# A change to a kernel

A Trainium2 kernel in raw Bass. Each change is traced through the code before it is run; then its result is given, and at the end why.

## The inputs

From the reference program:

~~~python
D_MODEL = 1024
BATCH = 1
SEQ = 128
DEPTH = 2
DEC_BATCH = 1
DEC_SEQ = 512
PAST_LEN = 128
GRID_W = 64
D_MIX = D_MODEL
SSD_WIDTH = D_MIX // 2
SSD_HEAD_DIM = 64
SSD_HEADS = SSD_WIDTH // SSD_HEAD_DIM
SSD_GROUPS = 2
SSD_STATE = 64
SSD_CONV = 5
SSD_CHUNK = 128
SSD_XBC = SSD_WIDTH + 2 * SSD_GROUPS * SSD_STATE
MLA_WIDTH = D_MIX - SSD_WIDTH
MLA_V_DIM = 64
MLA_HEADS = MLA_WIDTH // MLA_V_DIM
MLA_NOPE_DIM = 64
MLA_ROPE_DIM = 32
MLA_Q_RANK = 384
MLA_KV_RANK = 256
ROPE_THETA = 10000.0
Q_BLOCK = 128
D_FF = 2816
N_EXPERTS = 8
TOP_K = 2
D_FF_EXPERT = 1408
N_DENSE_LAYERS = (DEPTH + 1) // 2
N_MOE_LAYERS = DEPTH // 2
N_MOD = 6
EPS = 1e-6
IN_COLS = SSD_WIDTH + SSD_XBC + 2 * SSD_HEADS + MLA_Q_RANK + MLA_KV_RANK + MLA_ROPE_DIM
kernel_name = "hybrid_ssd_mla_prefix_diffusion_step"
~~~

The reference program's inputs, by name, type and shape:

~~~text
x_prompt: float32 [1, 128, 1024]
x_sample: float32 [1, 512, 1024]
cache_ckv: float32 [1, 2, 128, 256]
cache_krope: float32 [1, 2, 128, 32]
state_ssm: float32 [1, 2, 2, 8, 64, 64]
c: float32 [1, 1024]
c_ctx: float32 [1024]
w_mod: float32 [2, 1024, 6144]
b_mod: float32 [2, 6144]
norm_pre_mix: float32 [2, 1024]
norm_post_mix: float32 [2, 1024]
norm_pre_ffn: float32 [2, 1024]
norm_post_ffn: float32 [2, 1024]
w_in: float32 [2, 1024, 1968]
conv_w: float32 [2, 5, 768]
conv_b: float32 [2, 768]
dt_bias: float32 [2, 2, 8]
a_log: float32 [2, 2, 8]
d_skip: float32 [2, 8]
ssd_norm: float32 [2, 512]
q_norm: float32 [2, 384]
w_uq: float32 [2, 384, 768]
kv_norm: float32 [2, 256]
w_ukv: float32 [2, 256, 1024]
mla_norm: float32 [2, 512]
w_out: float32 [2, 1024, 1024]
ffn_w_gate: float32 [1, 1024, 2816]
ffn_w_up: float32 [1, 1024, 2816]
ffn_w_down: float32 [1, 2816, 1024]
moe_router: float32 [1, 1024, 8]
moe_w_gate: float32 [1, 8, 1024, 1408]
moe_w_up: float32 [1, 8, 1024, 1408]
moe_w_down: float32 [1, 8, 1408, 1024]
~~~

## The kernel

This version passes the check below. Parts that the changes do not touch are left out, as marked.

~~~python
from contextlib import ExitStack
import concourse.bass as bass
from concourse import mybir
F32 = mybir.dt.float32
F32R = mybir.dt.float32r
U32 = mybir.dt.uint32
ALU = mybir.AluOpType
ACT = mybir.ActivationFunctionType
AX_X = mybir.AxisListType.X
P = 128
D = 1024
KD = D // P
LAT = 512
CTX = 128
T = LAT + CTX
TB = T // P
LB = LAT // P
HT = T // 2
SEQ_OF = [0] * LB + [1]
SSDW, NH, HD, NG, NS = 512, 8, 64, 2, 64
# ... lines 21 to 24 left out
QR, KVR, ROPE, NOPE, VD = 384, 256, 32, 64, 64
# ... lines 26 to 35 left out
FE = 1408
FT = FE // P
NE = 8
# ... lines 39 to 41 left out
class Signal:
    def __init__(self, nc, ctx, name):
        self.sem = ctx.enter_context(nc.semaphore(name))
        self.base = 0
        self.sent = 0
    def up(self, n=1):
        self.sent += n
        return self.sem, n
    def at(self, n):
        return self.sem, self.base + n
    def close(self):
        self.base, self.sent = self.base + self.sent, 0
def insert_dim(ap, at, n):
    dims = [list(d) for d in ap.ap]
    dims.insert(at, [0, n])
    return bass.AP(tensor=ap.tensor, offset=ap.offset, ap=dims)
class Program:
    def __init__(self, nc, io, ctx):
        self.nc, self.io, self.ctx = nc, io, ctx
# ... lines 61 to 64 left out
        sb = self.sb
        self.psum = ctx.enter_context(nc.psum_tensor("psum", [P, 8, 512], F32))
        self.x = sb("x", [P, TB, D])
        self.ident = sb("ident", [P, P])
        self.ones = sb("ones", [P, P])
# ... lines 70 to 81 left out
    def sb(self, name, shape, dt=F32, ctx=None):
        return (ctx or self.ctx).enter_context(self.nc.sbuf_tensor(name, shape, dt))
    def sig(self, name):
        if name not in self.signals:
            self.signals[name] = self.free.pop() if self.free else Signal(self.nc, self.ctx, name)
        return self.signals[name]
# ... lines 88 to 95 left out
    def link(eng, ins):
        count[0] += 1
        ins.then_inc(*signal.up())
        eng.wait_ge(*signal.at(count[0]))
    return link
def stage_setup(p):
    nc, io = p.nc, p.io
    c_in = p.sig("c_in")
    consts, pool_chain, silu_done = p.sig("consts"), p.sig("pool_chain"), p.sig("silu_done")
    with nc.Block() as block:
        @block.sync
        def _(sp):
            with nc.allow_non_contiguous_dma(reason="2048 conditioning values, one per partition row"):
                sp.dma_start(p.silu_c[:, :, 0], io["c"].rearrange("o (k p) -> p (o k)", p=P)).then_inc(*c_in.up(16))
                sp.dma_start(p.silu_c[:, :, 1], io["c_ctx"].rearrange("(k p) -> p k", p=P)).then_inc(*c_in.up(16))
        @block.gpsimd
        def _(pool):
# ... lines 113 to 117 left out
            pool.affine_select(out=p.ident[:], in_=p.ident[:], compare_op=ALU.not_equal, fill=1.0, base=0,
                               pattern=[[-1, P]], channel_multiplier=1)
            for tile, fill in ((p.tri, 0.0), (p.far, FAR)):
                pool.affine_select(out=tile[:, 0], in_=tile[:, 0], compare_op=ALU.is_ge, fill=fill, base=0,
                                   pattern=[[1, P]], channel_multiplier=-1)
                last = pool.affine_select(out=tile[:, 1], in_=tile[:, 1], compare_op=ALU.is_ge, fill=fill, base=0,
                                          pattern=[[-1, P]], channel_multiplier=1)
            last.then_inc(*consts.up())
        @block.scalar
        def _(act):
            act.wait_ge(*c_in.at(32))
            act.activation(p.silu_c[:], p.silu_c[:], ACT.Silu).then_inc(*silu_done.up())
            act.wait_ge(*silu_done.at(1))
# ... lines 131 to 139 left out
        self.p, self.units, self.bank, self.ring = p, units, bank, ring
# ... lines 141 to 211 left out
def stage_first_modulation(p):
    nc, io = p.nc, p.io
    x_in, small, dve_c = p.sig("x_in"), p.sig("mod_small"), p.sig("dve_chain")
# ... lines 215 to 220 left out
            def _(sp):
                mod.load(sp)
            @block.scalar
            def _(act):
                with nc.allow_non_contiguous_dma(reason="bias and gains, feature-major"):
                    for l in range(2):
                        act.dma_start(p.b_mod[:, l], io["b_mod"][l].rearrange("(k p) -> p k", p=P)).then_inc(*small.up(16))
                        for j, name in enumerate(("norm_pre_mix", "norm_post_mix", "norm_pre_ffn", "norm_post_ffn")):
                            act.dma_start(p.gains[:, l, j], io[name][l].rearrange("(k p) -> p k", p=P)
                                          ).then_inc(*small.up(16))
                act.dma_start(p.x[:, 0:LB], io["x_sample"].rearrange("o (b p) d -> p (o b) d", p=P)).then_inc(*x_in.up(16))
                act.dma_start(p.x[:, LB], io["x_prompt"].rearrange("o p d -> p (o d)")).then_inc(*x_in.up(16))
                act.wait_ge(*x_in.at(32))
            @block.tensor
            def _(pe):
                pe.wait_ge(*wide_ready.at(1))
                for step in range(len(mod.steps)):
                    mod.on_tensor(pe, step)
# ... lines 239 to 251 left out
def stage_pre_norm(p, l, which, hT, split=None, weights=None, clear=None):
# ... lines 253 to 264 left out
                def _(sp):
                    for i in range(2):
                        weights.load(sp, i)
# ... lines 268 to 293 left out
            def _(pe):
                for b in range(TB):
                    pe.wait_ge(*xn.at(b + 1))
                    if b >= 4:
                        pe.wait_ge(*ev.at(b - 3))
                        pe.wait_ge(*far_ev.at(b - 3))
                    for k in range(KD):
                        last = pe.transpose(p.psum[:, 2 * (b % 4) + k // 4, (k % 4) * P:(k % 4 + 1) * P],
                                            xs[:, b % 2, k * P:(k + 1) * P], p.ident[:])
                    last.then_inc(*tr.up())
            @block.gpsimd
            def _(pool):
                if clear is not None:
                    pool.memset(clear, 0.0)
                if weights:
                    weights.first_split(pool)
                if split:
                    for b in range(TB):
                        pool.wait_ge(*far_hi.at(b + 1))
                        pool.tensor_tensor(of_block(split[1], b, far_), hf[:, b % 2, far_],
                                           of_block(split[0], b, far_).bitcast(F32), ALU.subtract).then_inc(*far_lo.up())
# ... lines 315 to 349 left out
        self.raw = raw_room[:, 0:2 * KD * self.WIDEST].rearrange("p (r c) -> p r c", r=2)
        self.hi = p.sb(f"win_hi{l}", [P, 2, KD * self.WIDEST], F32R, ctx=ctx)
        self.lo = p.sb(f"win_lo{l}", [P, 2, KD * self.WIDEST], F32R, ctx=ctx)
# ... lines 353 to 355 left out
        lo, hi = self.PIECES[i]
# ... lines 357 to 360 left out
        lo, hi = self.PIECES[i]
# ... lines 362 to 376 left out
def stage_in_proj(p, l, w, h_hi, h_lo, t):
    nc, io = p.nc, p.io
    mm, ev, pads, padded = p.sig("win_ps"), p.sig("win_evicted"), p.sig("win_pads"), p.sig("conv_padded")
# ... lines 380 to 411 left out
            def _(pool):
                pool.memset(pad[:, :, 0:2], 0.0)
                pool.memset(pad[:, :, 2 + LAT:6 + LAT], 0.0)
                pool.memset(pad[:, :, PADW - 2:PADW], 0.0).then_inc(*pads.up())
                for i in pieces[1:]:
                    w.split_lo(pool, i)
# ... lines 418 to 491 left out
def stage_ssd(p, l, t):
    nc, io = p.nc, p.io
# ... lines 494 to 507 left out
    with ExitStack() as own:
        def sb(name, shape):
            return p.sb(f"ssd_{name}{l}", shape, ctx=own)
# ... lines 511 to 541 left out
        with nc.Block() as block:
            @block.sync
            def _(sp):
                mod.load(sp)
                sp.wait_ge(*fin_out.at(1))
                for d in range(2):
                    for g in range(2):
                        sp.dma_start(io["new_ssm"][0, l, d, 4 * g:4 * g + 4].rearrange("(j h) q n -> (h q) j n", h=2),
                                     stl[:, d, :, g * NS:(g + 1) * NS]).then_inc(*fin_stored.up(16))
                sp.wait_ge(*fin_stored.at(64))
# ... lines 552 to 603 left out
            def _(pe):
# ... lines 605 to 643 left out
                for b in range(TB):
                    for g in range(NG):
                        part = slice(g * NS, (g + 1) * NS)
                        bank, col = (5 + g, b * P) if b < LB else (4 + 3 * g, 0)
# ... lines 648 to 666 left out
                for b in range(TB):
                    if b < LB:
                        if b >= 1:
                            pe.wait_ge(*inter_used.at(b))
                        for d in range(2):
                            for g in range(NG):
                                part = slice(g * NS, (g + 1) * NS)
# ... lines 674 to 692 left out
            def _(dve):
# ... lines 694 to 739 left out
                for g in range(NG):
                    part = slice(g * NS, (g + 1) * NS)
# ... lines 742 to 798 left out
def stage_attention(p, l, t, slots=None):
    nc, io = p.nc, p.io
# ... lines 801 to 811 left out
    with ExitStack() as own:
        def sb(name, shape):
            return p.sb(f"at_{name}{l}", shape, ctx=own)
# ... lines 815 to 841 left out
        with nc.Block() as block:
# ... lines 843 to 864 left out
            def _(pool):
                pool.memset(krt[:], 0.0).then_inc(*zeroed.up())
                if slots:
                    pool.memset(zeros[:], 0.0).then_inc(*zeroed.up())
# ... lines 869 to 991 left out
            def _(dve):
# ... lines 993 to 1007 left out
                dve.tensor_scalar(stat[:, 1], stat[:, 1], 1.0 / KVR, EPS, ALU.mult, ALU.add).then_inc(*mean.up())
# ... lines 1009 to 1012 left out
                for b in range(TB):
                    dve.scalar_tensor_tensor(out=ck[:, b], in0=ck[:, b], scalar=rstd[:, 1, b:b + 1], in1=kvrow[:],
                                             op0=ALU.mult, op1=ALU.mult)
                    dve.tensor_scalar(cq[:, b], cq[:, b], rstd[:, 0, b:b + 1], None, ALU.mult).then_inc(*kvn.up())
# ... lines 1017 to 1064 left out
                def largest(n):
# ... lines 1066 to 1072 left out
                    dve.tensor_scalar(m[:, 1:2], m[:, 0:1], -SCALE, None, ALU.mult).then_inc(*mx_ready.up())
                def take_block(b):
                    dve.wait_ge(*o_ps.at(NH * (b + 1)))
                    link(dve, dve.reciprocal(total[:, b % 2], total[:, b % 2]))
                    dve.tensor_tensor(o[:, b].rearrange("p (h c) -> p h c", h=NH),
                                      p.psum[:, 6].rearrange("p (h c) -> p h c", h=NH),
                                      total[:, b % 2].to_broadcast([P, NH, VD]), ALU.mult).then_inc(*o_ev.up())
# ... lines 1080 to 1104 left out
def gate_rows(p, pe, l, which, gr_ps, gr_ev, first_bank=0):
# ... lines 1106 to 1110 left out
def stage_out_proj(p, l, t):
    nc, io = p.nc, p.io
# ... lines 1113 to 1119 left out
    with ExitStack() as own:
        def sb(name, shape):
            return p.sb(f"op_{name}{l}", shape, ctx=own)
        quarter = D // 4
        raw = t["qkv_room"][:, 0:2 * KD * quarter].rearrange("p (r k c) -> p r k c", r=2, k=KD)
        w_hi, w_lo = (p.sb(f"op_w_{n}{l}", [P, 4, KD, quarter], F32R, ctx=own) for n in ("hi", "lo"))
# ... lines 1126 to 1130 left out
        y_hi, y_lo = (p.sb(f"op_y_{n}{l}", [P, 2, KD, P], F32R, ctx=own) for n in ("hi", "lo"))
        rows = sb("rows", [P, 2, D])
        upd = t["qkv_room"][:, 2 * KD * quarter:2 * KD * quarter + 2 * D].rearrange("p (r c) -> p r c", r=2)
        parts = (t["y_ssd"], t["o"])
        with nc.Block() as block:
            @block.sync
            def _(sp):
                with nc.allow_non_contiguous_dma(reason="one gain per partition"):
                    sp.dma_start(gain[:, 0:4], io["ssd_norm"][l].rearrange("(k p) -> p k", p=P)).then_inc(*small.up(16))
                    sp.dma_start(gain[:, 4:8], io["mla_norm"][l].rearrange("(k p) -> p k", p=P)).then_inc(*small.up(16))
                for i in range(4):
                    if i >= 2:
                        sp.wait_ge(*lo_done.at(i - 1))
                    sp.dma_start(raw[:, i % 2], io["w_out"][l, :, i * quarter:(i + 1) * quarter].rearrange(
                        "(k p) f -> p k f", p=P)).then_inc(*landed[i % 2].up(16))
            @block.gpsimd
            def _(pool):
                pool.wait_ge(*landed[0].at(16))
                pool.tensor_copy(w_hi[:, 0], raw[:, 0]).then_inc(*hi_done.up())
                for i in range(4):
                    pool.wait_ge(*hi_done.at(i + 1))
                    pool.tensor_tensor(w_lo[:, i], raw[:, i % 2], w_hi[:, i].bitcast(F32),
                                       ALU.subtract).then_inc(*lo_done.up())
            @block.scalar
            def _(act):
                n = 0
                for b in range(TB):
                    for j, part in enumerate(parts):
                        act.activation(junk[:, 0:512], part[:, b], ACT.Square, accum_out=stat[:, b, j:j + 1]).then_inc(*sq.up())
# ... lines 1160 to 1163 left out
                for b in range(TB):
# ... lines 1165 to 1168 left out
                    if 1 <= b < 4:
                        act.wait_ge(*landed[b % 2].at(16 * (b // 2 + 1)))
                        act.wait_ge(*hi_done.at(b))
                        act.activation(w_hi[:, b], raw[:, b % 2], ACT.Copy).then_inc(*hi_done.up())
                for b in range(TB):
                    act.wait_ge(*mm.at(b + 1))
                    for half in range(2):
                        act.activation(junk[:, 0:512], p.psum[:, 4 + 2 * (b % 2) + half], ACT.Square,
                                       accum_out=stat2[:, b, half:half + 1]).then_inc(*sq2.up())
                        act.wait_ge(*sq2.at(2 * b + half + 1))
# ... lines 1179 to 1181 left out
            def _(pe):
                gate_rows(p, pe, l, 0, gr_ps, gr_ev)
                pe.wait_ge(*gr_ev.at(1))
                def turn(b):
# ... lines 1186 to 1188 left out
                    for k in range(KD):
                        part = parts[k // 4]
# ... lines 1191 to 1209 left out
            def _(dve):
                link = chained(dve_c)
                dve.wait_ge(*gr_ps.at(1))
                dve.tensor_copy(rows[:].rearrange("p s (a c) -> p (s a) c", a=2), p.psum[:, 0:4]).then_inc(*gr_ev.up())
                dve.wait_ge(*sq.at(2 * TB))
                dve.tensor_scalar(stat[:], stat[:], 1.0 / 512, EPS, ALU.mult, ALU.add).then_inc(*mean.up())
# ... lines 1216 to 1238 left out
def take_residual(p, dve, link, b, src, rows, upd, stat2, rstd2, sq2, m2, r2, res):
    s = SEQ_OF[b]
    dve.wait_ge(*sq2.at(2 * b + 2))
    link(dve, dve.tensor_tensor(stat2[:, b, 0:1], stat2[:, b, 0:1], stat2[:, b, 1:2], ALU.add))
    dve.tensor_scalar(stat2[:, b, 0:1], stat2[:, b, 0:1], 1.0 / D, EPS, ALU.mult, ALU.add).then_inc(*m2.up())
    dve.wait_ge(*r2.at(b + 1))
    link(dve, dve.reciprocal(rstd2[:, b:b + 1], rstd2[:, b:b + 1]))
    link(dve, dve.scalar_tensor_tensor(
        out=upd[:, b % 2].rearrange("p (a c) -> p a c", a=2), in0=src, scalar=rstd2[:, b:b + 1],
        in1=rows[:, s].rearrange("p (a c) -> p a c", a=2), op0=ALU.mult, op1=ALU.mult))
    dve.tensor_tensor(p.x[:, b], p.x[:, b], upd[:, b % 2], ALU.add).then_inc(*res.up())
I32 = mybir.dt.int32
SL = P
MAX_BLOCKS = (2 * T - NE) // SL + NE
# ... lines 1253 to 1313 stand in the diff
                    for k in range(KD):
# ... lines 1315 to 1367 stand in the diff
                link(dve, dve.tensor_scalar(eb[:], eb[:], float(NE - 1), None, ALU.min))
                link(dve, dve.tensor_tensor(fresh[:, 1:], eb[:, 1:], eb[:, 0:MAX_BLOCKS - 1], ALU.not_equal))
                link(dve, dve.memset(fresh[:, 0:1], 1.0))
                link(dve, dve.tensor_copy(r["table"][:, 0:MAX_BLOCKS], eb[0:1, :]))
                link(dve, dve.tensor_copy(r["table"][:, MAX_BLOCKS:2 * MAX_BLOCKS], fresh[0:1, :]))
                link(dve, dve.tensor_copy(r["table"][:, 2 * MAX_BLOCKS:2 * MAX_BLOCKS + 1], end[0:1, NE - 1:NE]))
                dve.wait_ge(*e2_done.at(1))
                share = r["share"]
                link(dve, dve.tensor_scalar(share[:, 0], e2[:], 1.0, None, ALU.add))
                link(dve, dve.reciprocal(share[:, 0], share[:, 0]))
                link(dve, dve.tensor_tensor(share[:, 1], e2[:], share[:, 0], ALU.mult))
    p.close_stage()
G_PIECES = 2 * FT
PIECES = G_PIECES + KD
SLOT = [i % 4 for i in range(G_PIECES)] + [2, 3, 0, 1, 2, 3, 2, 3]
PAIR = [i % 4 for i in range(G_PIECES)] + [2, 3, 0, 1, 2, 3, 2, 3]
def last_user(table, i):
    for j in range(i - 1, i - 1 - PIECES, -1):
        if table[j % PIECES] == table[i]:
            return j
GW = 256
GROUPS = [(c, min(c + GW, FE), D // (2 * (min(c + GW, FE) - c))) for c in range(0, FE, GW)]
NGR = len(GROUPS)
GROUP_PIECES = [(g, j) for g, (_, _, deep) in enumerate(GROUPS) for j in range(KD // deep)]
# ... lines 1392 to 1397 stand in the diff
SPLIT = GU + SPLIT_F
SPLIT_GROUPS = SPLIT_F * P // GW
LANDINGS = [(0, 1), (1, 2), (2, 4), (4, 8), (8, 12), (12, 16), (16, 20), (20, 22), (22, 26), (26, SPLIT), (SPLIT, EXPERT_PIECES)]
LANDING_OF = [n for n, (lo, hi) in enumerate(LANDINGS) for _ in range(lo, hi)]
def stage_sparse_experts(p, l, r):
    nc, io = p.nc, p.io
    sem = p.sig
    N, WG = EXPERT_PIECES, NGR - SPLIT_GROUPS
    raw_in = [sem(f"ex_raw_in{first}_") for first, _ in LANDINGS]
    hi_done, lo_done, piece_done = sem("ex_hi_done"), sem("ex_lo_done"), sem("ex_piece_done")
    gate_act, hid, ht_done, hh_done, hl_done, whole_done = (sem(f"ex_{n}") for n in (
        "gate_act", "hid", "hid_turned", "hid_hi", "hid_lo", "hid_whole"))
    zeroed = sem("ex_zero")
    x_in, x_turned, he_hi_done, he_lo_done = sem("ex_x_in"), sem("ex_x_turned"), sem("ex_he_hi"), sem("ex_he_lo")
    y_out, y_stored = sem("ex_y_out"), sem("ex_y_stored")
    credit = {lo_done: SPLIT, piece_done: N, hid: 2, whole_done: WG, ht_done: 1, x_turned: 1}
# ... lines 1414 to 1421 stand in the diff
        whole = sb("whole", [P, WHOLE_F, SL])
        sg, hf = sb("sg", [P, GW]), sb("hf", [P, GW])
        xg, ysb = sb("xg", [P, D]), sb("ysb", [P, D])
        spare = sb("spare", [P, len(credit)])
        def raw_of(i):
            return raw[:, i] if i < own_raw else p.x[:, i - own_raw]
        def source(e, i):
            if i < GU:
                return io["moe_gate_up"][bass.ds(e, 1), i].rearrange("o p c -> p (o c)")
            f = i - GU
            return io["moe_w_down"][0, bass.ds(e, 1), f * P:(f + 1) * P, :].rearrange("o p c -> p (o c)")
        def slot_rows(first):
            return r["slots"][bass.ds(first, SL)]
        def n_blocks(eng):
            return eng.value_load(r["table"][0:1, 2 * MAX_BLOCKS:2 * MAX_BLOCKS + 1], min_val=1, max_val=MAX_BLOCKS)
# ... lines 1437 to 1452 stand in the diff
                                sp.wait_ge(*piece_done.at(b * N + i + 1))
# ... lines 1454 to 1459 stand in the diff
                    for j in range(2):
                        act.activation(he_hi[:, 4 * j:4 * j + 4].rearrange("p k s -> p (k s)"),
                                       p.psum[:, 6 + j], ACT.Copy).then_inc(*he_hi_done.up(1))
                def take_outputs():
                    for half in range(2):
                        act.activation(ysb[:, half * 512:(half + 1) * 512], p.psum[:, half], ACT.Copy).then_inc(*y_out.up(1))
                act.wait_ge(*zeroed.at(len(credit) + 1))
                act.dma_start(r["slots"][0:SL], ysb[:]).then_inc(*y_stored.up(16))
                n = n_blocks(act)
                act.wait_ge(*x_turned.at(2))
                take_tokens()
                with act.Fori(0, MAX_BLOCKS) as b:
                    with act.If(b < n):
                        def gate(g):
                            lo, hi, _ = GROUPS[g]
                            act.wait_ge(*piece_done.at((b + 1) * N + GROUP_LAST[g] + 1))
                            act.wait_ge(*hid.at(b * NGR + g + 2))
                            act.activation(sg[:, 0:hi - lo], p.psum[:, 2 + g % 2, 0:hi - lo], ACT.Silu).then_inc(*gate_act.up(1))
                        def take_hidden(g):
# ... lines 1479 to 1481 left out
                            if g < SPLIT_GROUPS:
                                act.activation(hh[:, lo // P:hi // P], src, ACT.Copy).then_inc(*hh_done.up(1))
                            else:
                                act.activation(whole[:, lo // P - SPLIT_F:hi // P - SPLIT_F], src,
                                               ACT.Copy).then_inc(*whole_done.up(1))
                        for i in range(SPLIT):
                            lo, hi = LANDINGS[LANDING_OF[i]]
                            act.wait_ge(*raw_in[LANDING_OF[i]].at(16 * (hi - lo) * (b + 1)))
                            act.wait_ge(*piece_done.at(b * N + (SPLIT + i - RING + 1 if i < RING else N + i - RING + 1)))
                            act.activation(wh[:, i % RING], raw_of(i), ACT.Copy).then_inc(*hi_done.up(1))
                            if i == RING - 1:
                                act.wait_ge(*piece_done.at((b + 1) * N))
# ... lines 1494 to 1496 left out
                                act.dma_start(slot_rows(b * SL), ysb[:]).then_inc(*y_stored.up(16))
# ... lines 1498 to 1505 left out
                        act.wait_ge(*x_turned.at(b + 3))
                        take_tokens()
                act.wait_ge(*piece_done.at((n + 1) * N))
# ... lines 1509 to 1511 left out
                act.dma_start(slot_rows(n * SL), ysb[:]).then_inc(r["y_last"], 16)
            @block.tensor
            def _(pe):
                def turn_tokens():
# ... lines 1516 to 1518 left out
                    last.then_inc(*x_turned.up(1))
                n = n_blocks(pe)
                pe.wait_ge(*zeroed.at(len(credit) + 1))
                pe.wait_ge(*x_in.at(16))
                turn_tokens()
                with pe.Fori(0, MAX_BLOCKS) as b:
                    with pe.If(b < n):
# ... lines 1526 to 1553 left out
                        for f in range(FT):
# ... lines 1555 to 1574 left out
                            if f == 5:
                                pe.wait_ge(*x_in.at(16 * (b + 2)))
                                turn_tokens()
            @block.vector
            def _(dve):
                def take_tokens(done):
                    for j in range(2):
                        dve.wait_ge(*he_hi_done.at(2 * done + j + 1))
                        part = slice(4 * j, 4 * j + 4)
# ... lines 1584 to 1592 left out
                with dve.Fori(0, MAX_BLOCKS) as b:
                    with dve.If(b < n):
                        def hidden(g):
# ... lines 1596 to 1599 left out
                            dve.tensor_tensor(hf[:, 0:w], p.psum[:, 2 + g % 2, w:2 * w], sg[:, 0:w], ALU.mult).then_inc(*hid.up(1))
                        def low_hidden(g):
                            lo, hi, _ = GROUPS[g]
                            part = slice(lo // P, hi // P)
                            src = p.psum[:, 4 + g % 2, 0:hi - lo].rearrange("p (f s) -> p f s", s=P)
                            dve.wait_ge(*hh_done.at(b * SPLIT_GROUPS + g + 1))
                            dve.tensor_tensor(hl[:, part], src, hh[:, part].bitcast(F32), ALU.subtract).then_inc(*hl_done.up(1))
# ... lines 1607 to 1619 left out
def stage_combine(p, l, r):
    nc, io = p.nc, p.io
# ... lines 1622 to 1626 left out
    with ExitStack() as own:
        def sb(name, shape):
            return p.sb(f"co_{name}{l}", shape, ctx=own)
        got = sb("got", [P, TB, 2, D])
        junk, rows, upd = sb("junk", [P, 512]), sb("rows", [P, 2, D]), sb("upd", [P, 2, D])
# ... lines 1632 to 1634 left out
        with nc.Block() as block:
            @block.gpsimd
            def _(pool):
                pool.wait_ge(r["y_last"], 16)
                for b in range(TB):
                    for j in range(2):
                        pool.indirect_dma_start(
                            out=got[:, b, j], out_offset=None, in_=r["slots"],
                            in_offset=bass.IndirectOffsetOnAxis(ap=r["slot"][:, j, b:b + 1], axis=0)
                            ).then_inc(*fetched[b].up(16))
            @block.sync
            def _(sp):
                sp.dma_start(p.x[:], r["kept_x"].rearrange("(b p) d -> p b d", p=P)).then_inc(*x_back.up(16))
                for b in range(TB):
                    sp.wait_ge(*res.at(b + 1))
                    out = io["y_sample"][0, b * P:(b + 1) * P] if b < LB else io["y_prompt"][0]
                    sp.dma_start(out, p.x[:, b]).then_inc(*stored.up(16))
                sp.wait_ge(*stored.at(16 * TB))
            @block.scalar
            def _(act):
                for b in range(TB):
                    act.wait_ge(*mixed.at(b + 1))
                    for half in range(2):
                        act.activation(junk[:], mix(b)[:, half], ACT.Square,
                                       accum_out=stat2[:, b, half:half + 1]).then_inc(*sq2.up())
                        act.wait_ge(*sq2.at(2 * b + half + 1))
                    act.wait_ge(*m2.at(b + 1))
                    act.activation(rstd2[:, b:b + 1], stat2[:, b, 0:1], ACT.Sqrt).then_inc(*r2.up())
            @block.tensor
            def _(pe):
                gate_rows(p, pe, l, 1, gr_ps, gr_ev)
            @block.vector
            def _(dve):
                link = chained(dve_c)
                def blend(b):
                    dve.wait_ge(*fetched[b].at(32))
                    link(dve, dve.tensor_scalar(got[:, b, 0], got[:, b, 0], r["share"][:, 0, b:b + 1], None, ALU.mult))
                    dve.scalar_tensor_tensor(out=got[:, b, 0], in0=got[:, b, 1], scalar=r["share"][:, 1, b:b + 1],
                                             in1=got[:, b, 0], op0=ALU.mult, op1=ALU.add).then_inc(*mixed.up())
# ... lines 1674 to 1682 left out
def stage_dense(p, l, hi, lo, acc):
    nc, io = p.nc, p.io
    halves_ff = 2
    sem = lambda name: p.ctx.enter_context(nc.semaphore(f"{name}{l}"))
# ... lines 1687 to 1690 left out
    with ExitStack() as own:
        def sb(name, shape, dt=F32):
            return p.sb(f"ex_{name}{l}", shape, dt, ctx=own)
        raw = sb("raw", [P, 2, FE])
# ... lines 1695 to 1705 left out
        with nc.Block() as block:
            @block.sync
            def _(sp):
                with sp.Fori(0, halves_ff) as e:
                    for i in range(PIECES):
                        sp.wait_ge(lo_done, (e + 1) * PIECES + i - 1)
                        sp.dma_start(raw[:, i % 2, 0:size(i)].rearrange("p (k c) -> p k c", c=P),
                                     source(e, i)).then_inc(raw_in[i % 2], 16)
            @block.scalar
            def _(act):
                with act.Fori(0, halves_ff) as e:
                    for i in range(PIECES):
                        act.wait_ge(raw_in[i % 2], e * (8 * PIECES) + 16 * (i // 2 + 1))
                        act.wait_ge(piece_done, (e + 1) * PIECES + last_user(SLOT, i) + 1)
                        act.activation(wh[:, SLOT[i], 0:size(i)], raw[:, i % 2, 0:size(i)], ACT.Copy).then_inc(hi_done, 1)
# ... lines 1721 to 1728 left out
            def _(pool):
                with pool.Fori(0, halves_ff) as e:
                    for i in range(PIECES):
                        pool.wait_ge(hi_done, e * PIECES + i + 1)
                        ins = pool.tensor_tensor(wl[:, SLOT[i], 0:size(i)], raw[:, i % 2, 0:size(i)],
                                                 wh[:, SLOT[i], 0:size(i)].bitcast(F32), ALU.subtract)
                        ins.then_inc(lo_done, 1)
# ... lines 1736 to 1755 left out
            def _(dve):
# ... lines 1757 to 1760 left out
                with dve.Fori(0, halves_ff) as e:
                    links = 0
                    def link(ins):
                        nonlocal links
                        links += 1
                        ins.then_inc(chain, 1)
                        dve.wait_ge(chain, e * n_link + links)
                    for i in range(PIECES):
# ... lines 1769 to 1782 left out
                        else:
                            m = acc[:, i - G_PIECES].rearrange("p (a c) -> p a c", a=2)
                            dve.tensor_tensor(m, m, halves, ALU.add).then_inc(taken, 1)
    p.close_stage()
def stage_ffn_out(p, l, acc, token_major):
    nc, io = p.nc, p.io
# ... lines 1789 to 1791 left out
    with ExitStack() as own:
        def sb(name, shape):
            return p.sb(f"fo_{name}{l}", shape, ctx=own)
        junk, rows, upd = sb("junk", [P, 512]), sb("rows", [P, 2, D]), sb("upd", [P, 2, D])
# ... lines 1796 to 1800 left out
        with nc.Block() as block:
            @block.scalar
            def _(act):
                for b in range(TB):
                    if not token_major:
                        act.wait_ge(*mm.at(b + 1))
                    for half in range(2):
                        act.activation(junk[:], source(b)[:, half], ACT.Square,
                                       accum_out=stat2[:, b, half:half + 1]).then_inc(*sq2.up())
                        act.wait_ge(*sq2.at(2 * b + half + 1))
                    act.wait_ge(*m2.at(b + 1))
                    act.activation(rstd2[:, b:b + 1], stat2[:, b, 0:1], ACT.Sqrt).then_inc(*r2.up())
            @block.tensor
            def _(pe):
                gate_rows(p, pe, l, 1, gr_ps, gr_ev)
                for b in range(0 if token_major else TB):
                    if b >= 2:
                        pe.wait_ge(*res.at(b - 1))
                    for k in range(KD):
                        last = pe.transpose(p.psum[:, 4 + 2 * (b % 2) + k // 4, (k % 4) * P:(k % 4 + 1) * P],
                                            acc[:, k, b * P:(b + 1) * P], p.ident[:])
                    last.then_inc(*mm.up())
            @block.vector
            def _(dve):
                link = chained(dve_c)
                dve.wait_ge(*gr_ps.at(1))
                link(dve, dve.tensor_copy(rows[:].rearrange("p s (a c) -> p (s a) c", a=2), p.psum[:, 0:4]))
                for b in range(TB):
                    take_residual(p, dve, link, b, source(b), rows, upd,
                                  stat2, rstd2, sq2, m2, r2, res)
    p.close_stage()
def build(nc, io):
    with ExitStack() as ctx:
        p = Program(nc, io, ctx)
        slot_dram = nc.dram_tensor("slots", (SLOT_ROWS, D), F32, kind="Internal").ap()
        slots = {"slots": slot_dram}
        for name in ("cleared", "dispatched", "y_last"):
            slots[name] = ctx.enter_context(nc.semaphore(f"slots_{name}"))
# ... lines 1839 to 1842 left out
        for l in range(2):
            with ExitStack() as mixer:
                def sb(name, shape, where=mixer):
                    return p.sb(f"mx_{name}{l}", shape, ctx=where)
# ... lines 1847 to 1868 left out
                    p.retire(prefix)
            with ExitStack() as ffn:
                if l % 2 == 0:
                    acc = p.sb(f"acc{l}", [P, KD, T], ctx=ffn)
                    with ExitStack() as inner:
                        hi = p.sb(f"h_hi{l}", [P, KD, T], F32R, ctx=inner)
                        lo = p.sb(f"h_lo{l}", [P, KD, T], F32R, ctx=inner)
                        stage_pre_norm(p, l, 1, None, (hi, lo), clear=acc[:])
                        stage_dense(p, l, hi, lo, acc)
                    stage_ffn_out(p, l, acc, token_major=False)
                else:
                    r = {"kept_x": nc.dram_tensor("kept_x", (T, D), F32, kind="Internal").ap(),
# ... lines 1881 to 1890 stand in the diff
                    stage_combine(p, l, r)
def rope_tables():
    import numpy as np
    rows = LAT // 64
    row = np.repeat(np.arange(rows, dtype=np.float32), 64)
    col = np.tile(np.arange(64, dtype=np.float32), rows)
    half = ROPE // 2
    inv = (np.float32(10000.0) ** (-np.arange(0, half, 2, dtype=np.float32) / half)).astype(np.float32)
    ar, ac = row[:, None] * inv[None, :], col[:, None] * inv[None, :]
    ang = np.concatenate([ar, ar, ac, ac], axis=-1).astype(np.float32)
    sign = np.repeat(np.array([-1, 1, -1, 1], np.float32), half // 2)
    return np.cos(ang).astype(np.float32), (np.sin(ang) * sign).astype(np.float32)
def expert_pieces(gate, up):
    import numpy as np
    g, u = gate.reshape(NE, KD, P, FE), up.reshape(NE, KD, P, FE)
    out = []
    for lo, hi, deep in GROUPS:
# ... lines 1908 to 1910 left out
    return np.ascontiguousarray(np.concatenate(out, axis=1))
# ... lines 1912 to 1921 left out
    io = {}
    for name, a in arrays.items():
        io[name] = nc.dram_tensor(name, a.shape, mybir.dt.from_np(a.dtype), kind="ExternalInput").ap()
    for name, shape in _OUTS.items():
        io[name] = nc.dram_tensor(f"out_{name}", shape, F32, kind="ExternalOutput").ap()
# ... lines 1927 to 1929 left out
~~~

## The check

Each version is built for the chip and then run in the instruction-level simulator with its race detector on. The run must end, and the outputs must be finite and agree with the reference within bounds. A version can fail by a data race, a semaphore race, a deadlock, NaN or inf, wrong values, a read of memory that it has not written, or a refusal by the build. The simulator fills memory that was never written with NaN and refuses most reads of bytes that still belong to an earlier tile. The race detector takes semaphore waits and drains, with what follows from them, as order. Queue order serves between TensorE's matmuls and transposes, except in the row-tile case below; on another engine it does not order a compute instruction's write after an earlier compute instruction's read, whatever the distance. It also counts as data races, when nothing orders them, two engines on one PSUM bank and 32-partition quadrant, reads included; two matmuls from different row tiles of one tiling mode into one bank and quadrant; and two Pool instructions in which different Q7 cores both read or both write the same 16 partitions, the cores being counted from each operand's start partition. A wait on an engine's compute instruction covers its earlier compute instructions. Most reads of SBUF or PSUM bytes last written under another tensor's name are refused, padding included.

## Change 1, to the kernel above

~~~diff
--- before.py
+++ after.py
@@ -1253,61 +1253,57 @@
 SLOT_ROWS = (MAX_BLOCKS + 2) * SL
 def stage_router(p, l, hT, r):
     nc, io = p.nc, p.io
-    r_in, lg_ps, best, e2_done, turned_act, turned_dve, iota_done, pos_ps, ht_ps = (
-        p.sig(n) for n in ("router_in", "router_ps", "router_best", "router_exp", "router_ht_act", "router_ht_dve",
-                           "router_iota", "router_pos", "router_ht_ps"))
-    mask_ready, strict_ready, slots_ready = p.sig("router_mask"), p.sig("router_strict"), p.sig("router_slots")
+    r_in, lg_ps, lg_rows, lg_turned, best, e2_done, turned_act, turned_dve, iota_done, pos_ps, ht_ps, padded = (
+        p.sig(n) for n in ("router_in", "router_ps", "router_rows", "router_turned", "router_best", "router_exp",
+                           "router_ht_act", "router_ht_dve", "router_iota", "router_pos", "router_ht_ps", "router_padded"))
+    mask_ready, strict_ready = p.sig("router_mask"), p.sig("router_strict")
     x_kept = p.sig("router_x_kept")
     dve_c = p.sig("dve_chain")
     ht = r["ht"]
     with ExitStack() as own:
         def sb(name, shape, dt=F32):
             return p.sb(f"rt_{name}{l}", shape, dt, ctx=own)
-        wr = sb("wr", [P, KD, NE])
+        wr = sb("wr", [P, KD, 32])
+        rows = sb("rows", [P, T])
         lg, top = sb("lg", [P, TB, NE]), sb("top", [P, TB, 8])
         idx, idf = sb("idx", [P, TB, 8], U32), sb("idf", [P, TB, 8])
-        iota, iota_b = sb("iota", [P, NE]), sb("iota_b", [P, MAX_BLOCKS])
+        full = (T + SL - 1) // SL
+        iota, iota_b, iota_n = sb("iota", [P, NE]), sb("iota_b", [P, MAX_BLOCKS]), sb("iota_n", [P, full])
         strict = sb("strict", [P, P])
         diff, e2 = sb("diff", [P, TB]), sb("e2", [P, TB])
         hit = sb("hit", [P, 2, TB, NE])
-        mask = sb("mask", [P, TB, NE])
+        mask = sb("mask", [P, TB + 1, NE])
         place, chosen = sb("place", [P, TB, NE]), sb("chosen", [P, 2, TB, NE])
         slot_f = sb("slot_f", [P, 2, TB])
-        cnt, nb, end, part = (sb(n, [P, NE]) for n in ("cnt", "nb", "end", "part"))
+        over = sb("over", [P, NE, full])
+        nb, end = sb("nb", [P, NE]), sb("end", [P, NE])
         start = sb("start", [P, NE])
         before = sb("before", [P, MAX_BLOCKS, NE])
         eb, fresh = sb("eb", [P, MAX_BLOCKS]), sb("fresh", [P, MAX_BLOCKS])
         with nc.Block() as block:
             @block.sync
             def _(sp):
-                sp.dma_start(wr[:], io["moe_router"][0].rearrange("(k p) e -> p k e", p=P)).then_inc(*r_in.up(16))
+                sp.wait_ge(*padded.at(1))
+                sp.dma_start(wr[:, :, 0:NE], io["moe_router"][0].rearrange("(k p) e -> p k e", p=P)).then_inc(*r_in.up(16))
                 sp.dma_start(r["kept_x"].rearrange("(b p) d -> p b d", p=P), p.x[:]).then_inc(*x_kept.up(16))
                 sp.wait_ge(*r_in.at(16))
                 sp.wait_ge(*x_kept.at(16))
             @block.gpsimd
             def _(pool):
-                for tile, n in ((iota, NE), (iota_b, MAX_BLOCKS)):
-                    pool.iota(tile[:], pattern=[[1, n]], base=0, channel_multiplier=0,
+                for tile, n, step in ((iota, NE, 1), (iota_b, MAX_BLOCKS, 1), (iota_n, full, SL)):
+                    pool.iota(tile[:], pattern=[[step, n]], base=0, channel_multiplier=0,
                               allow_small_or_imprecise_dtypes=True).then_inc(*iota_done.up())
                 pool.tensor_tensor(strict[:], p.tri[:, 0], p.ident[:], ALU.subtract).then_inc(*strict_ready.up())
-                pool.wait_ge(*slots_ready.at(1))
-                pool.wait_ge(*turned_act.at(TB))
-                pool.wait_ge(*turned_dve.at(TB))
-                pool.wait_ge(r["cleared"], 16 * (MAX_BLOCKS + 1))
-                for j in range(2):
-                    for b in range(TB):
-                        pool.indirect_dma_start(
-                            out=r["slots"], out_offset=bass.IndirectOffsetOnAxis(ap=r["slot"][:, j, b:b + 1], axis=0),
-                            in_=ht[:, b], in_offset=None).then_inc(r["dispatched"], 16)
             @block.tensor
             def _(pe):
                 pe.wait_ge(*r_in.at(16))
-                for b in range(TB):
-                    for k in range(KD):
-                        last = pe.matmul(p.psum[:, 0, b * NE:(b + 1) * NE], hT[:, k, b * P:(b + 1) * P], wr[:, k, :],
-                                         start=(k == 0), stop=(k == KD - 1))
+                for turn in range(2):
+                    for bank, (lo, hi) in enumerate(((0, 512), (512, T))):
+                        for g in range(4):
+                            last = pe.matmul(p.psum[32 * g:32 * (g + 1), bank, 0:hi - lo], wr[:, 4 * turn + g, :],
+                                             hT[:, 4 * turn + g, lo:hi], start=(turn == 0), stop=(turn == 1))
                 last.then_inc(*lg_ps.up())
-                for b in range(TB):
+                def turn_rows(b):
                     if b >= 2:
                         pe.wait_ge(*turned_act.at(b - 1))
                         pe.wait_ge(*turned_dve.at(b - 1))
@@ -1315,53 +1311,70 @@
                         last = pe.transpose(p.psum[:, 4 + 2 * (b % 2) + k // 4, (k % 4) * P:(k % 4 + 1) * P],
                                             hT[:, k, b * P:(b + 1) * P], p.ident[:])
                     last.then_inc(*ht_ps.up())
+                turn_rows(0)
+                pe.wait_ge(*lg_rows.at(2))
+                for b in range(TB):
+                    last = pe.transpose(p.psum[:, 2 + b // 4, (b % 4) * P:(b % 4 + 1) * P], rows[:, b * P:(b + 1) * P],
+                                        p.ident[:])
+                last.then_inc(*lg_turned.up())
+                for b in range(1, TB):
+                    turn_rows(b)
                 pe.wait_ge(*mask_ready.at(1))
                 pe.wait_ge(*strict_ready.at(1))
-                for b in range(TB + 1):
-                    for j in range(min(b + 1, TB)):
-                        last = pe.matmul(p.psum[:, 1, b * NE:(b + 1) * NE], strict[:] if j == b else p.ones[:],
-                                         mask[:, j, :], start=(j == 0), stop=(j == min(b, TB - 1)))
+                n = (TB + 1) * NE
+                pe.matmul(p.psum[:, 0, 0:n], strict[:], mask[:].rearrange("p b e -> p (b e)"), start=True, stop=False)
+                for j in range(TB):
+                    last = pe.matmul(p.psum[:, 0, (j + 1) * NE:n], p.ones[:], insert_dim(mask[:, j], 1, TB - j),
+                                     start=False, stop=(j == TB - 1))
                 last.then_inc(*pos_ps.up())
             @block.scalar
             def _(act):
+                act.wait_ge(*lg_ps.at(1))
+                act.activation(rows[:, 512:T], p.psum[:, 1, 0:T - 512], ACT.Copy).then_inc(*lg_rows.up())
                 for b in range(TB):
                     act.wait_ge(*ht_ps.at(b + 1))
                     act.activation(ht[:, b, 0:512], p.psum[:, 4 + 2 * (b % 2)], ACT.Copy).then_inc(*turned_act.up())
+                    if b < 2:
+                        act.activation(ht[:, b, 512:D], p.psum[:, 5 + 2 * (b % 2)], ACT.Copy).then_inc(*turned_dve.up())
                 act.wait_ge(*best.at(1))
                 act.activation(e2[:], diff[:], ACT.Exp).then_inc(*e2_done.up())
             @block.vector
             def _(dve):
                 link = chained(dve_c)
+                dve.memset(wr[:], 0.0).then_inc(*padded.up())
+                dve.memset(mask[:, TB], 0.0)
                 dve.wait_ge(*lg_ps.at(1))
-                link(dve, dve.tensor_copy(lg[:], p.psum[:, 0, 0:TB * NE].rearrange("p (b e) -> p b e", b=TB)))
+                dve.tensor_copy(rows[:, 0:512], p.psum[:, 0]).then_inc(*lg_rows.up())
+                dve.wait_ge(*lg_turned.at(1))
+                dve.tensor_reduce(lg[:, 0:4], p.psum[:, 2].rearrange("p (b g c) -> p b c g", b=4, g=4)[:, :, 0:NE],
+                                  AX_X, ALU.add)
+                link(dve, dve.tensor_reduce(lg[:, 4], p.psum[:, 3, 0:P].rearrange("p (g c) -> p c g", g=4)[:, 0:NE],
+                                            AX_X, ALU.add))
                 for b in range(TB):
                     link(dve, dve.max(top[:, b], lg[:, b]))
                     link(dve, dve.max_index(idx[:, b], top[:, b], lg[:, b]))
                 link(dve, dve.tensor_copy(idf[:], idx[:]))
                 dve.tensor_tensor(diff[:], top[:, :, 1], top[:, :, 0], ALU.subtract).then_inc(*best.up())
-                dve.wait_ge(*iota_done.at(2))
+                dve.wait_ge(*iota_done.at(3))
                 for n in range(2):
                     link(dve, dve.tensor_tensor(hit[:, n], insert_dim(iota[:], 1, TB),
                                                 idf[:, :, n].to_broadcast([P, TB, NE]), ALU.is_equal))
-                dve.tensor_tensor(mask[:], hit[:, 0], hit[:, 1], ALU.add).then_inc(*mask_ready.up())
-                for b in range(TB):
+                dve.tensor_tensor(mask[:, 0:TB], hit[:, 0], hit[:, 1], ALU.add).then_inc(*mask_ready.up())
+                for b in range(2, TB):
                     dve.wait_ge(*ht_ps.at(b + 1))
                     dve.tensor_copy(ht[:, b, 512:D], p.psum[:, 5 + 2 * (b % 2)]).then_inc(*turned_dve.up())
                 dve.wait_ge(*pos_ps.at(1))
-                link(dve, dve.tensor_copy(cnt[:], p.psum[:, 1, TB * NE:(TB + 1) * NE]))
-                link(dve, dve.tensor_scalar(nb[:], cnt[:], 0.5, None, ALU.is_gt))
-                for j in range(1, (T + SL - 1) // SL):
-                    link(dve, dve.tensor_scalar(part[:], cnt[:], j * SL + 0.5, None, ALU.is_gt))
-                    link(dve, dve.tensor_tensor(nb[:], nb[:], part[:], ALU.add))
+                link(dve, dve.tensor_tensor(over[:], p.psum[:, 0, TB * NE:(TB + 1) * NE].to_broadcast([P, NE, full]),
+                                            insert_dim(iota_n[:], 1, NE), ALU.is_gt))
+                link(dve, dve.tensor_reduce(nb[:], over[:], AX_X, ALU.add))
                 link(dve, dve.tensor_tensor_scan(end[:], p.ones[:, 0:NE], nb[:], 0.0, ALU.mult, ALU.add))
                 link(dve, dve.tensor_tensor(start[:], end[:], nb[:], ALU.subtract))
                 link(dve, dve.tensor_scalar(start[:], start[:], float(SL), float(SL), ALU.mult, ALU.add))
-                link(dve, dve.tensor_tensor(place[:], p.psum[:, 1, 0:TB * NE].rearrange("p (b e) -> p b e", b=TB),
+                link(dve, dve.tensor_tensor(place[:], p.psum[:, 0, 0:TB * NE].rearrange("p (b e) -> p b e", b=TB),
                                             insert_dim(start[:], 1, TB), ALU.add))
-                for n in range(2):
-                    link(dve, dve.tensor_tensor(chosen[:, n], hit[:, n], place[:], ALU.mult))
+                link(dve, dve.tensor_tensor(chosen[:], hit[:], insert_dim(place[:], 1, 2), ALU.mult))
                 link(dve, dve.tensor_reduce(slot_f[:], chosen[:], AX_X, ALU.add))
-                dve.tensor_copy(r["slot"][:], slot_f[:]).then_inc(*slots_ready.up())
+                link(dve, dve.tensor_copy(r["slot"][:], slot_f[:]))
                 link(dve, dve.tensor_tensor(before[:], insert_dim(end[:], 1, MAX_BLOCKS),
                                             iota_b[:].to_broadcast([P, MAX_BLOCKS, NE]), ALU.is_le))
                 link(dve, dve.tensor_reduce(eb[:], before[:], AX_X, ALU.add))
@@ -1392,6 +1405,7 @@
 GROUP_LAST = [max(i for i, (of, _) in enumerate(GROUP_PIECES) if of == g) for g in range(NGR)]
 GU = len(GROUP_PIECES)
 EXPERT_PIECES = GU + FT
+OWN_RAW = EXPERT_PIECES - TB
 RING = 5
 WHOLE_F = 3
 SPLIT_F = FT - WHOLE_F
@@ -1414,8 +1428,7 @@
     with ExitStack() as own:
         def sb(name, shape, dt=F32):
             return p.sb(f"ex_{name}{l}", shape, dt, ctx=own)
-        own_raw = N - TB
-        raw = sb("raw", [P, own_raw, D])
+        own_raw, raw = OWN_RAW, r["raw"]
         wh, wl = sb("wh", [P, RING, D], F32R), sb("wl", [P, RING, D], F32R)
         he_hi, he_lo = sb("he_hi", [P, KD, SL], F32R), sb("he_lo", [P, KD, SL], F32R)
         hh, hl = sb("hh", [P, SPLIT_F, SL], F32R), sb("hl", [P, SPLIT_F, SL], F32R)
@@ -1437,16 +1450,17 @@
         with nc.Block() as block:
             @block.sync
             def _(sp):
-                sp.wait_ge(r["dispatched"], 16 * 2 * TB)
                 sp.wait_ge(*zeroed.at(len(credit) + 1))
                 n = n_blocks(sp)
                 with sp.Fori(0, MAX_BLOCKS) as b:
                     with sp.If(b < n):
                         e = sp.value_load(r["table"][0:1, bass.ds(b, 1)], min_val=0, max_val=NE - 1)
                         fresh = sp.value_load(r["table"][0:1, bass.ds(b + MAX_BLOCKS, 1)], min_val=0, max_val=1)
-                        sp.wait_ge(*x_turned.at(b + 1))
-                        sp.dma_start(xg[:], slot_rows((b + 1) * SL)).then_inc(*x_in.up(16))
                         for i in range(N):
+                            if i == RING:
+                                sp.wait_ge(r["dispatched"], 16 * 2 * TB)
+                                sp.wait_ge(*x_turned.at(b + 1))
+                                sp.dma_start(xg[:], slot_rows((b + 1) * SL)).then_inc(*x_in.up(16))
                             if i < SPLIT:
                                 sp.wait_ge(*lo_done.at(b * SPLIT + i + 1))
                             else:
@@ -1454,6 +1468,14 @@
                             sp.dma_start(raw_of(i), source(e, i), cond=fresh).then_inc(*raw_in[LANDING_OF[i]].up(16))
                 sp.wait_ge(*x_turned.at(n + 1))
                 sp.dma_start(xg[:], slot_rows((n + 1) * SL)).then_inc(*x_in.up(16))
+            @block.gpsimd
+            def _(pool):
+                pool.wait_ge(r["cleared"], 16 * (MAX_BLOCKS + 1))
+                for j in range(2):
+                    for b in range(TB):
+                        pool.indirect_dma_start(
+                            out=r["slots"], out_offset=bass.IndirectOffsetOnAxis(ap=r["slot"][:, j, b:b + 1], axis=0),
+                            in_=r["ht"][:, b], in_offset=None).then_inc(r["dispatched"], 16)
             @block.scalar
             def _(act):
                 def take_tokens():
@@ -1881,10 +1903,11 @@
                          "slot": p.sb("slot", [P, 2, TB], U32, ctx=ffn),
                          "share": p.sb("share", [P, 2, TB], ctx=ffn),
                          "table": p.sb("table", [1, 2 * MAX_BLOCKS + 2], I32, ctx=ffn),
+                         "raw": p.sb("ex_raw", [P, OWN_RAW, D], ctx=ffn),
                          **slots}
+                    r["ht"] = r["raw"][:, OWN_RAW - TB:OWN_RAW]
                     with ExitStack() as norm:
                         hT = p.sb(f"hTf{l}", [P, KD, T], ctx=norm)
-                        r["ht"] = p.sb("ht", [P, TB, D], ctx=norm)
                         stage_pre_norm(p, l, 1, hT)
                         stage_router(p, l, hT, r)
                     stage_sparse_experts(p, l, r)
~~~

### Trace

1. The diff, hunk by hunk.
 - Router signals: adds `lg_rows`, `lg_turned`, `padded`; drops `slots_ready`.
 - Router tiles: `wr` becomes [128,8,32]; `rows` [128,640], `iota_n` [128,5] and `over` [128,8,5] are new; `mask` gains a sixth block; `cnt` and `part` go.
 - Sync: waits `padded`, then loads `wr[:, :, 0:NE]`. Pool: a third iota; the dispatch leaves the router.
 - TensorE: logits into banks 0 and 1 by column tiles, transposes of `rows` into banks 2 and 3, `turn_rows` in banks 4 to 7, positions in bank 0.
 - ScalarE: copies bank 1, and for b<2 also copies the upper half of `ht`, raising `turned_dve`.
 - VectorE: memsets, reductions, and the `ht` copy only for b in 2..4.
 - Experts: `raw` comes from `r`, `ht` is its last five slots, dispatch runs on Pool, and the `xg` load moves to i == RING.

2. Logits. `dve.memset(wr[:], 0.0).then_inc(*padded.up())` precedes the DMA, which waits `padded.at(1)`; TensorE waits `r_in.at(16)`. For g=0..3 the output is partitions 32g..32g+31, with 512 columns in bank 0 and 128 in bank 1. Turn 0 uses k=g, turn 1 uses k=4+g. Does one start clear another group's sum? The Trainium skill's PSUM page puts the clear per bank and 32-partition quadrant, so each g keeps its own. The contraction is 128 rows, so only column tiles differ, and those may share a bank. Padding columns yield zeros, so all 128 partitions of the output are written.

3. Turned logits. `rows[:, 0:512]` is VectorE's copy from bank 0, `rows[:, 512:T]` ScalarE's from bank 1, both after `lg_ps.at(1)`. Their increments of `lg_rows` are unordered, but `pe.wait_ge(*lg_rows.at(2))` needs both of the only two. Transposes b=0..3 fill bank 2, b=4 fills `psum[:, 3, 0:128]`. The reduction views [128,4,8,4] and [128,8,4], summing the four g values into `lg`. The second reduction's link covers the first as an earlier instruction of the engine.

4. Positions. `mask[:, TB]` is memset before `mask_ready` on the same engine, so that wait covers it. The strict matmul starts columns 0:48 of bank 0; j=0 adds to 8:48 with five repeats of `mask[:, 0]`, j=4 adds to 40:48 with one. Columns 40:48 hold totals. Bank 0's earlier reader finished before `lg_rows.at(2)`. `over` compares counts with 0,128,256,384,512, and its sum is the ceiling of count over 128. It has only one PSUM input. `chosen` matches [128,2,5,8] on both sides. `iota_done.at(3)` matches three iotas.

5. The `ht` copies, by hand. `turn_rows(b)` writes banks 4,5 for even b and 6,7 for odd b. ScalarE for b=0 reads bank 4 (`turned_act` 1) and bank 5 (`turned_dve` 1); for b=1 it reads bank 6 (`turned_act` 2) and bank 7 (`turned_dve`). VectorE for b=2 waits `ht_ps.at(3)`, reads bank 5, and raises `turned_dve`. Totals are 2+3=5, as before.
 TensorE before b=2 waits `turned_act.at(1)` and `turned_dve.at(1)`. Could VectorE meet the latter? No: its first increment needs `ht_ps.at(3)`, which follows this very wait. Only ScalarE's b=0 increment can.
 Before b=3, TensorE waits `turned_act.at(2)` and `turned_dve.at(2)`. Which increments can bring `turned_dve` from 1 to 2? After `turn_rows(2)`, `ht_ps` is 3, and VectorE's b=2 copy may run as soon as its own chain has reached it. ScalarE's second copy for b=1 is the other candidate.

6. Is ScalarE's b=1 upper copy ordered before VectorE's b=2 copy? VectorE's waits up to there are `lg_ps`, `lg_turned`, its own chain, `iota_done.at(3)` and `ht_ps.at(3)`. `lg_turned` carries ScalarE only up to its bank 1 copy. `ht_ps.at(3)` carries `turned_act.at(1)` and `turned_dve.at(1)`, both ScalarE b=0. None reaches ScalarE b=1. The reverse direction has nothing either: ScalarE b=1 waits only `ht_ps.at(2)`.
 So the sequence ScalarE b=0 (1), VectorE b=2 (2), ScalarE b=1 (3) is allowed. `turned_act.at(2)` does not help: it is attached to the bank 6 copy, before the bank 7 copy on that queue. With `turned_dve` at 2 from VectorE, `turn_rows(3)` may overwrite bank 7 while ScalarE still reads it. Before the diff, all five increments of `turned_dve` came from VectorE in order, so 2 named exactly b=1. Now the wait at 2 can be met by either of two unordered increments. VectorE's ten max instructions make the bad timing unlikely, but a delay is not an order.

7. The wait before b=4, `turned_dve.at(3)`. By then ScalarE b=0 and b=1 and VectorE b=2 are the available ones, since VectorE b=3 needs `ht_ps.at(4)`, which follows the wait for 2. If 2 was met by VectorE, then 3 can be met by ScalarE b=1 or by VectorE b=3. This shares the same cause.

8. `ht` in `raw`. GROUPS has five groups of four pieces and one of two, so GU=22, N=33, OWN_RAW=28 and `ht` is slots 23..27. Can a weight landing overwrite it while dispatch reads? Sync loads only slots 0..4 before `sp.wait_ge(r["dispatched"], 16 * 2 * TB)`; Pool issues ten DMAs of 16, giving 160. That closes it. Name and tensor are the same for writer and reader.

9. Moving `xg` to i == 5. Block b's `x_in` was issued in iteration b; TensorE at f == 5 of block b needs the load of iteration b+1. Its five preceding pieces wait `lo_done` credited by SPLIT, thus on block b's pieces 0..4, which TensorE's f == 5 does not gate. No cycle shows. `r["slot"]` is linked in the router, whose Block ends before the Pool dispatch.

10. The clear. ScalarE's store to `slots[0:SL]` no longer follows `cleared` through the router. Which rows the clear covers is in left-out lines; no finding rests on it. SBUF: `raw` is now live during the router, but that total cannot be formed from printed lines.

11. Weighing. The logits, positions and dispatch close. The fault certain from printed lines is `turned_dve`: two engines raise it without order between ScalarE b=1 and VectorE b=2, and TensorE waits on the intermediate value 2. The bank 7 overwrite is its consequence on some schedules; the ambiguous wait is present on all. The forecast is a report of a semaphore race in the router, at the wait in `turn_rows(3)`.

Verdict before the run: it fails with a semaphore race (chance of passing: 17 in 100).

### Result

The version failed with a semaphore race.

~~~text
SemaphoreRace: DVE (I-12273) increments semaphore 176:ssd_fin_stored from 130 to 131 and is not ordered after PE (I-12189)'s wait for it >= 130, which can be met by Activation (I-12224) (incremented it to 130) and also by this update: on hardware the wait may pass after either.
~~~

## Trying a fix

Steps 5 and 6 found it: the message's semaphore is `turned_dve`, with 128 as base. 130 is `turned_dve.at(2)` before `turn_rows(3)`; Activation's b=1 copy and DVE's b=2 copy (130 to 131) can both meet it. VectorE must first wait for both ScalarE increments.

~~~diff
--- before.py
+++ after.py
@@ -1361,4 +1361,5 @@
                                                 idf[:, :, n].to_broadcast([P, TB, NE]), ALU.is_equal))
                 dve.tensor_tensor(mask[:, 0:TB], hit[:, 0], hit[:, 1], ALU.add).then_inc(*mask_ready.up())
+                dve.wait_ge(*turned_dve.at(2))
                 for b in range(2, TB):
                     dve.wait_ge(*ht_ps.at(b + 1))
~~~

VectorE's three increments now follow both of ScalarE's, which the wait for 2 counts, so 2 means b=1 and 3 means b=2. No cycle arises: ScalarE's copies need only `ht_ps` 1 and 2, which TensorE raises without needing `mask_ready`. The totals stay at five. The main risk is a fault hidden behind this stop, such as the moved dispatch or the clear in left-out lines. Chance of passing: 77 in 100.

The patched version passed the check.

The run confirms that the wait placed before VectorE's copies satisfies the check; the patched version was not run on a chip. It cures the fault, because both ScalarE increments now precede VectorE's three. It gives up the overlap of VectorE's b=2 copy with ScalarE's b=1 copies. "VectorE must first wait" is too strong: a separate signal for ScalarE's upper copies, awaited before b=2 and b=3, would name them too. "Need only" is too narrow as well: ScalarE first waits `lg_ps`, and TensorE waits `lg_rows.at(2)` before `turn_rows(1)`. None of those increments needs the new wait, so no cycle arises.

## Why change 1 failed

The message itself gives the deciding rule: a wait that either of two updates can meet does not say which has happened. An increment left uncounted is safe if ordered after the wait or after the counted increments; VectorE's was neither. Before the change VectorE raised all five, in order.

A chip could be harmed (not run): if VectorE's count arrives first, TensorE may write bank 7 while ScalarE reads it. The Trainium skill's PSUM page says such a collision raises an error and mostly returns wrong data.

The trace in hindsight. The forecast was right, and step 6 decided it. Step 7 is false where it first leaves VectorE b=3 out of the increments available at the wait before b=4. `turn_rows(3)` comes before that wait and raises `ht_ps` to 4, so VectorE b=3 is available there, as step 7's next sentence itself assumes. The message shows the other order of step 6's pair, Activation second and DVE third; the race is the same. The result bears out step 6's remark that a delay is not an order. Step 7's wait at(3) has the same cause; the patched version keeps it, and there it counts both ScalarE increments and VectorE's b=2, with VectorE's b=3 ordered after those. Step 10 left the clear's rows open because those lines are left out, and step 9 used a credit whose application is left out.

To carry over. When part of a semaphore's increments moves to another engine, check each intermediate wait on it: if an increment that the wait need not count can also meet it in place of one that it counts, and is ordered neither after the wait nor after the increments that it counts, the wait no longer says which of them have happened.
